# A change to a kernel

A Trainium2 kernel in Tile for eight cores. Each change is traced through the code before it is run; then its result is given, and at the end why.

## The inputs

From the reference program:

~~~python
D_MODEL = 2048
BATCH = 1
SEQ = 256
DEPTH = 1
PLE_DIM = 256
ATTN_HEADS = 8
ATTN_HEAD_DIM = 128
ATTN_BLOCK = 128
MLSTM_HEADS = 4
MLSTM_QK_DIM = 128
MLSTM_V_DIM = 256
MLSTM_CHUNK = 64
CONV_WIDTH = 4
ATTN_WIDTH = ATTN_HEADS * ATTN_HEAD_DIM
MLSTM_QK_WIDTH = MLSTM_HEADS * MLSTM_QK_DIM
MLSTM_WIDTH = MLSTM_HEADS * MLSTM_V_DIM
MIX_WIDTH = ATTN_WIDTH + MLSTM_WIDTH
D_FF = -(-8 * D_MODEL // (3 * 256)) * 256
IN_WIDTHS = (ATTN_WIDTH, ATTN_WIDTH, ATTN_WIDTH, ATTN_HEADS,
             MLSTM_QK_WIDTH, MLSTM_QK_WIDTH, MLSTM_WIDTH, MLSTM_HEADS, MLSTM_HEADS, MLSTM_WIDTH)
IN_COLS = sum(IN_WIDTHS)
EPS = 1e-6
kernel_name = 'fox_mlstm_parallel_hybrid_block'
_first_inputs = setup_float32
_narrow_inputs = setup_float32
~~~

The reference program's inputs, by name, type and shape, before any split over the cores:

~~~text
x: bfloat16 [1, 256, 2048]
p: bfloat16 [1, 1, 256, 256]
w_norm_mix: bfloat16 [1, 2048]
w_in: bfloat16 [1, 2048, 6160]
fox_f_bias: bfloat16 [1, 8]
q_norm_w: bfloat16 [1, 128]
k_norm_w: bfloat16 [1, 128]
mlstm_conv_w: bfloat16 [1, 4, 1024]
mlstm_conv_b: bfloat16 [1, 1024]
mlstm_i_bias: bfloat16 [1, 4]
mlstm_f_bias: bfloat16 [1, 4]
mlstm_out_norm_w: bfloat16 [1, 1024]
w_out: bfloat16 [1, 2048, 2048]
w_norm_ffn: bfloat16 [1, 2048]
w_ffn_gate: bfloat16 [1, 2048, 5632]
w_ffn_up: bfloat16 [1, 2048, 5632]
w_ffn_down: bfloat16 [1, 5632, 2048]
w_norm_ple: bfloat16 [1, 2048]
w_ple_gate: bfloat16 [1, 2048, 2048]
w_ple_proj: bfloat16 [1, 256, 2048]
w_ple_post_norm: bfloat16 [1, 2048]
~~~

## The kernel

This version passes the check below.

~~~python
import concourse.bass as bass
from concourse import mybir
from concourse.replica_groups import get_cc_xor_peer_info, get_hbm_peer
BF = mybir.dt.bfloat16
F32 = mybir.dt.float32
ALU = mybir.AluOpType
ACTF = mybir.ActivationFunctionType
AX = mybir.AxisListType
GROUPS = [list(range(8))]
EPS = 1e-6
QS = 128 ** -0.5
BIG = 1e30
D = 2048
NFF = 704
def input_shard_spec():
    c = ("core_a", "core_b", "hbm")
    q = ("hbm", "core_a", "core_b")
    pair = ("core_a", "core_b")
    return {
        "x": (None, None, "hbm"),
        "w_norm_mix": (None, "hbm"),
        "w_in": (None, "hbm", None),
        "fox_f_bias": (None, c),
        "mlstm_i_bias": (None, pair),
        "mlstm_f_bias": (None, pair),
        "mlstm_out_norm_w": (None, c),
        "w_out": (None, None, q),
        "w_norm_ffn": (None, q),
        "w_ffn_gate": (None, None, c),
        "w_ffn_up": (None, None, c),
        "w_ffn_down": (None, c, None),
        "w_norm_ple": (None, q),
        "w_ple_gate": (None, None, q),
        "w_ple_proj": (None, None, q),
        "w_ple_post_norm": (None, q),
    }
class InOrder:
    def __init__(self, tc, eng):
        self.tc, self.eng, self.last, self.on = tc, eng, None, True
    def __getattr__(self, name):
        fn = getattr(self.eng, name)
        def call(*a, **k):
            one = fn(*a, **k)
            ins = getattr(one, "ins", None)
            if ins is not None:
                if self.on and self.last is not None:
                    self.tc.add_manual_dep(ins, self.last, mybir.DependencyInfo(mybir.DependencyClass.NoSync,
                                                                                mybir.DependencyReason.DATA))
                self.last = ins.name
            return one
        return call
def kernel(tc, ins, outs):
    nc = tc.nc
    out = outs[0][0]
    V, A, PE, GP, SP = nc.vector, nc.scalar, nc.tensor, nc.gpsimd, nc.sync
    with tc.sbuf_pool(name="sb", bufs=1) as sb, tc.sbuf_pool(name="wk", bufs=2) as wk, tc.sbuf_pool(name="ov", bufs=1) as ov, \
            tc.psum_pool(name="ps", bufs=5) as ps, tc.psum_pool(name="pq", bufs=1) as pq, tc.psum_pool(name="pt", bufs=2) as pt:
        def T(name, shape, dt=F32):
            return sb.tile(shape, dt, name=name)
        def O(name, kb, shape, dt=F32):
            return ov.tile(shape, dt, name=name, offset=int(kb * 1024))
        def P(name, shape=(128, 512), dt=F32):
            return ps.tile(list(shape), dt, name=name, tag="acc")
        def PQ(name, shape=(128, 512), dt=F32):
            return pq.tile(list(shape), dt, name=name, tag="own")
        def PT(name, shape, dt=BF):
            return pt.tile(list(shape), dt, name=name, tag="tp")
        mm = PE.matmul
        tsl = [slice(0, 128), slice(128, 256)]
        rvg = T("rvg", [128, 8])
        rvq = [T(f"rvq{t}", [128, 2, 1, 128]) for t in range(2)]
        rvm = [T(f"rvm{t}", [128, 2, 128]) for t in range(2)]
        rvv = [T(f"rvv{t}", [128, 3, 128]) for t in range(2)]
        rvo = [T(f"rvo{t}", [128, 1, 128]) for t in range(2)]
        m1 = [T(f"m1{h}", [128, 256], BF) for h in range(2)]
        e1 = [T(f"e1{h}", [128, 8, 256], BF) for h in range(2)]
        m2 = [T(f"m2{h}", [128, 258 + 4 * h], BF) for h in range(2)]
        e2 = [T(f"e2{h}", [128, 8, 258 + 4 * h], BF) for h in range(2)]
        m3 = [T(f"m3{h}", [128, 8, 256], BF) for h in range(2)]
        e3 = [e1[h][:, :, 0:256] for h in range(2)]
        m4 = [T(f"m4{h}", [128, 258 + 2 * h], BF) for h in range(2)]
        m5 = [T(f"m5{h}", [128, 256], BF) for h in range(2)]
        shared = [rvg[:]] + [r[:] for r in rvq + rvm + rvv + rvo + e1 + e2]
        with tc.collective(replica_groups=GROUPS, shared_outs=shared, sems=21) as cc:
            body(tc, ins, out, T, O, P, PQ, PT, wk, cc, rvg, rvq, rvm, rvv, rvo, m1, e1, m2, e2, m3, e3, m4, m5)
def body(tc, ins, out, T, O, P, PQ, PT, wk, cc, rvg, rvq, rvm, rvv, rvo, m1, e1, m2, e2, m3, e3, m4, m5):
    nc = tc.nc
    GP, SP = nc.gpsimd, nc.sync
    V, A, PE = (InOrder(tc, e) for e in (nc.vector, nc.scalar, nc.tensor))
    mm = PE.matmul
    tsl = [slice(0, 128), slice(128, 256)]
    def swap(i, dst, src, ns=1500):
        for arm in tc.SwitchCoreId([mybir.EngineType.Pool]):
            pr = get_hbm_peer(arm.pa)
            cc.remote_dma(dst, src, remote_sem=cc.sems[i], pid=pr.peer_pid, routing_id=pr.peer_routing_id,
                          dma_engine_mask=pr.peer_dma_mask)
        cc.wait_inc(cc.sems[i], 16, acquire=[dst], expected_ns=ns)
    hist = []
    NOSYNC = mybir.DependencyInfo(mybir.DependencyClass.NoSync, mybir.DependencyReason.DATA)
    SYNC = mybir.DependencyInfo(mybir.DependencyClass.Sync, mybir.DependencyReason.DATA)
    def bulk(dst, src, after=None, depth=4):
        one = SP.dma_start(out=dst, in_=src)
        if hist:
            tc.add_manual_dep(one.ins, hist[-1], NOSYNC)
        if len(hist) >= depth:
            tc.add_manual_dep(one.ins, hist[-depth], SYNC)
        if after is not None:
            tc.add_manual_dep(one.ins, after, SYNC)
        hist.append(one.ins.name)
    xsrc = ins["x"][0].rearrange("(t p) d -> p t d", p=128)
    x = O("x", 24, [128, 2, 1024], BF)
    prm = T("prm", [8, 128], BF)
    bias = T("bias", [128, 3], BF)
    prm2 = T("prm2", [12, 128], BF)
    SP.dma_start(out=x[:, 0, :], in_=xsrc[:, 0, :])
    nc.scalar.dma_start(out=prm[:], in_=ins["w_norm_mix"][0].rearrange("(k p) -> k p", p=128))
    nc.scalar.dma_start(out=x[:, 1, :], in_=xsrc[:, 1, :])
    pid = SP.partition_id()
    j2 = pid // 2
    pidA = nc.scalar.partition_id()
    bA, oA = (pidA + 1) % 2, pidA % 2
    pidV = nc.vector.partition_id()
    jV = pidV // 2
    nc.scalar.preload_act_table_set("natural_log_exp_and_others")
    wsrc = ins["w_in"][0].rearrange("(k p) c -> p k c", p=128)
    wb = {}
    woff = {"aq": 0, "ak": 4, "mq": 8, "mk": 10, "mv": 12, "av": 16, "mo": 20}
    wg = T("wg", [128, 8, 16], BF)
    def load_in(nm, off, n, parts, **how):
        wb[nm] = O("w_" + nm, woff[nm], [128, 8, n], BF)
        m = 8 // parts
        for i in range(parts):
            bulk(wb[nm][:, i * m:(i + 1) * m, :], wsrc[:, i * m:(i + 1) * m, bass.ds(off, n)], **how)
    load_in("aq", j2 * 256, 256, 2)
    for i, goff in enumerate((3072, 5128)):
        SP.dma_start(out=wg[:, :, 8 * i:8 * i + 8], in_=wsrc[:, :, goff:goff + 8])
    load_in("ak", j2 * 256 + 1024, 256, 2)
    load_in("mq", j2 * 128 + 3080, 128, 2)
    load_in("mk", j2 * 128 + 3592, 128, 2)
    load_in("mv", j2 * 256 + 4104, 256, 2)
    load_in("av", j2 * 256 + 2048, 256, 2, depth=2)
    pin = T("pin", [128, 2, 256], BF)
    wpp = T("wpp", [128, 2, 256], BF)
    wo = T("wo", [128, 16, 256], BF)
    wosrc = ins["w_out"][0].rearrange("(k p) c -> p k c", p=128)
    rows = T("rows", [128, 3, 256], BF)
    gsrc = ins["w_ffn_gate"][0].rearrange("(k p) c -> p k c", p=128)
    usrc = ins["w_ffn_up"][0].rearrange("(k p) c -> p k c", p=128)
    wgu = []
    for c0, n in ((0, 384), (384, 320)):
        wgu.append(T(f"wgu{len(wgu)}", [128, 16, 2, n], BF))
    def load_gu(i, k):
        c0, n = ((0, 384), (384, 320))[i]
        bulk(wgu[i][:, k:k + 2, 0, :], gsrc[:, k:k + 2, c0:c0 + n])
        bulk(wgu[i][:, k:k + 2, 1, :], usrc[:, k:k + 2, c0:c0 + n])
    def load_row(i, nm):
        bulk(rows[:, i, :], ins[nm][0:1, :].partition_broadcast(128))
    ident = T("ident", [128, 128])
    with tc.high_priority():
        GP.memset(ident[:], 1.0)
        GP.affine_select(ident[:], ident[:], pattern=[[-1, 128]], compare_op=ALU.is_equal, fill=0.0, base=0,
                         channel_multiplier=1)
    identb = T("identb", [128, 128], BF)
    V.tensor_copy(identb[:], ident[:])
    ones = T("ones", [128, 128])
    V.memset(ones[:], 1.0)
    onesb = T("onesb", [128, 128], BF)
    V.memset(onesb[:], 1.0 / 128)
    onecb = T("onecb", [128, 1], BF)
    V.memset(onecb[:], 1.0)
    zrow = T("zrow", [128, 128])
    V.memset(zrow[:], 0.0)
    epsc = T("epsc", [128, 1])
    V.memset(epsc[:], EPS)
    nhalf = T("nhalf", [128, 8])
    V.memset(nhalf[:], -0.5)
    pidG = GP.partition_id()
    hdG = (pidG // 2) * 128
    for s_ in range(2):
        GP.dma_start(out=prm2[2 + 4 * s_:6 + 4 * s_, :], in_=ins["mlstm_conv_w"][0][:, bass.ds(hdG + 512 * s_, 128)])
        GP.dma_start(out=prm2[10 + s_:11 + s_, :], in_=ins["mlstm_conv_b"][0:1, bass.ds(hdG + 512 * s_, 128)])
    GP.dma_start(out=prm2[0:1, :], in_=ins["q_norm_w"][0:1, :])
    GP.dma_start(out=prm2[1:2, :], in_=ins["k_norm_w"][0:1, :])
    maskp = T("maskp", [128, 128])
    GP.memset(maskp[:], 0.0)
    GP.affine_select(maskp[:], maskp[:], pattern=[[1, 128]], compare_op=ALU.is_ge, fill=BIG, base=0,
                     channel_multiplier=-1)
    maskb = T("maskb", [128, 128], BF)
    GP.memset(maskb[:], 0.0)
    GP.affine_select(maskb[:], maskb[:], pattern=[[-1, 128]], compare_op=ALU.is_ge, fill=-BIG, base=0,
                     channel_multiplier=1)
    up = T("up", [128, 2, 259], BF)
    GP.memset(up[:], 0.0)
    GP.dma_start(out=bias[:, 0:1], in_=ins["fox_f_bias"][0:1, 0:1].partition_broadcast(128))
    GP.dma_start(out=bias[:, 1:2], in_=ins["mlstm_f_bias"][0:1, 0:1].partition_broadcast(128))
    GP.dma_start(out=bias[:, 2:3], in_=ins["mlstm_i_bias"][0:1, 0:1].partition_broadcast(128))
    uext = T("uext", [128, 256])
    nuext = T("nuext", [128, 256])
    GP.memset(uext[:], 1.0)
    GP.affine_select(uext[:, 0:128], uext[:, 0:128], pattern=[[1, 128]], compare_op=ALU.is_ge, fill=0.0, base=0,
                     channel_multiplier=-1)
    onw = T("onw", [128, 128], BF)
    GP.dma_start(out=onw[:], in_=ins["mlstm_out_norm_w"][0:1, :].partition_broadcast(128))
    wu = P("wu")
    for i in range(8):
        mm(wu[:, 0:128], identb[:], identb[:], start=True, stop=True)
    prp = PT("prp", [128, 33])
    PE.transpose(prp[:, 0:8], prm[0:8, :], identb[0:8, 0:8])
    wcol = T("wcol", [128, 8])
    V.tensor_copy(wcol[:], prp[:, 0:8])
    ssx = T("ssx", [128, 2])
    V.scalar_tensor_tensor(m3[0][:, 0:4, :].rearrange("p a b -> p (a b)"), x[:, 0, :], 1.0, x[:, 0, :], ALU.mult, ALU.mult, accum_out=ssx[:, 0:1])
    xhi = O("xhi", 28, [128, 8, 256], BF)
    xlo = O("xlo", 32, [128, 8, 256], BF)
    xt = []
    for i in range(2):
        tp = PT("xt", [128, 4, 256])
        for t in range(2):
            for k in range(4):
                kk = 4 * i + k
                PE.transpose(tp[:, k, tsl[t]], x[:, t, kk * 128:(kk + 1) * 128], identb[:])
        xt.append(tp)
        for k in range(4):
            kk = 4 * i + k
            if i == 0:
                A.activation(xhi[:, kk, :], tp[:, k, :], ACTF.Copy, scale=wcol[:, kk:kk + 1])
            else:
                V.tensor_scalar(xhi[:, kk, :], tp[:, k, :], wcol[:, kk:kk + 1], None, op0=ALU.mult)
    for i in range(2):
        tp = xt[i]
        for k in range(4):
            kk = 4 * i + k
            V.scalar_tensor_tensor(xlo[:, kk, :], tp[:, k, :], wcol[:, kk:kk + 1], xhi[:, kk, :], ALU.mult,
                                   ALU.subtract)
    A.activation(m3[1][:, 0:4, :].rearrange("p a b -> p (a b)"), x[:, 1, :], ACTF.Square, accum_out=ssx[:, 1:2])
    V.tensor_scalar(nuext[:], uext[:], -1.0, None, op0=ALU.mult)
    sg = T("sg", [128, 2, 4])
    go = T("go", [128, 2, 1])
    def proj_gates():
        gp = P("gp")
        for xx in (xhi, xlo):
            if xx is xlo:
                yield
            for t in range(2):
                for k in range(8):
                    mm(gp[:, 16 * t:16 * t + 16], xx[:, k, tsl[t]], wg[:, k, :], start=(t == 0 and xx is xhi and k == 0),
                       stop=(t == 1 and xx is xlo and k == 7))
        gpv = gp[:, 0:32].rearrange("p (t c) -> p t c", t=2)
        V.tensor_copy(sg[:, :, 0:1], gpv[:, :, bass.ds(jV * 2 + (pidV + 1) % 2, 1)])
        V.tensor_copy(sg[:, :, 1:2], gpv[:, :, bass.ds(jV + 12, 1)])
        V.tensor_copy(sg[:, :, 2:3], gpv[:, :, bass.ds(jV + 8, 1)])
        V.tensor_copy(sg[:, :, 3:4], ssx[:].rearrange("p (t c) -> p t c", c=1))
        swap(0, rvg[:], sg[:].rearrange("p t c -> p (t c)"))
        V.tensor_copy(go[:], gpv[:, :, bass.ds(pidV, 1)])
    psq, psm, psv, pso = {}, {}, {}, {}
    def proj_qk(t, i):
        nm = ("aq", "ak")[i]
        if i == 0:
            psq[t] = (P, PQ)[t]("p_qk", [128, 2, 2, 128])
        p_ = psq[t]
        for xx in (xhi, xlo):
            for h in range(2):
                for k in range(8):
                    mm(p_[:, i, h, :], wb[nm][:, k, h * 128:(h + 1) * 128], xx[:, k, tsl[t]],
                       start=(i == 0 and h == 0 and xx is xhi and k == 0), stop=(i == 1 and h == 1 and xx is xlo and k == 7))
                if i == 1 and h == 1 and xx is xlo:
                    s_ = wk.tile([128, 2, 1, 128], F32, name="sq_")
                    A.copy(s_[:], p_[:, :, bass.ds(bA, 1), :])
                    swap(1 + 4 * t, rvq[t][:], s_[:])
                    o_ = psq[t] = wk.tile([128, 2, 1, 128], F32, name="oq_")
                    A.copy(o_[:], p_[:, :, bass.ds(oA, 1), :])
                yield
    def proj_mqk(t):
        p_ = P("p_mqk", [128, 2, 128])
        for i, nm in enumerate(("mq", "mk")):
            for k in range(8):
                mm(p_[:, i, :], wb[nm][:, k, :], xhi[:, k, tsl[t]], start=(k == 0), stop=(k == 7))
            if i == 1:
                s_ = psm[t] = wk.tile([128, 2, 128], F32, name="sm_")
                A.copy(s_[:], p_[:])
                swap(2 + 4 * t, rvm[t][:], s_[:])
            yield
    def proj_v(t):
        p_ = P("p_v", [128, 2, 2, 128])
        for i, nm in enumerate(("mv", "av")):
            for k in range(8):
                mm(p_[:, i, :, :].rearrange("p h c -> p (h c)"), xhi[:, k, tsl[t]], wb[nm][:, k, :], start=(k == 0), stop=(k == 7))
                if k == 3:
                    yield
            if i == 1:
                b_ = psv[t] = wk.tile([128, 2, 2, 1, 128], F32, name="vb_")
                A.copy(b_[:, 0], p_[:, :, bass.ds(bA, 1), :])
                A.copy(b_[:, 1], p_[:, :, bass.ds(oA, 1), :])
                swap(3 + 4 * t, rvv[t][:], b_[:].rearrange("p a b o c -> p (a b o) c")[:, 0:3, :])
            yield
    def proj_o(t):
        p_ = pso[t] = P("p_o", [128, 2, 128])
        for k in range(8):
            mm(p_[:].rearrange("p h c -> p (h c)"), xhi[:, k, tsl[t]], wb["mo"][:, k, :], start=(k == 0), stop=(k == 7))
            if k == 3:
                yield
        s_ = wk.tile([128, 1, 128], F32, name="so_")
        A.copy(s_[:], p_[:, bass.ds(bA, 1), :])
        swap(4 + 4 * t, rvo[t][:], s_[:], None)
        o_ = pso[t] = wk.tile([128, 1, 128], F32, name="oo_")
        A.copy(o_[:], p_[:, bass.ds(oA, 1), :])
        yield
    pc = T("pc", [128, 12])
    wqs = T("wqs", [128, 1])
    hcb = T("hcb", [128, 2])
    dg = T("dg", [128, 8, 128], BF)
    def params():
        prp2 = PT("prp2", [128, 33])
        PE.transpose(prp2[:, 0:12], prm2[:], identb[0:12, 0:12])
        A.copy(pc[:], prp2[:, 0:12])
        V.tensor_scalar(wqs[:], pc[:, 0:1], QS, None, op0=ALU.mult)
        V.tensor_scalar(hcb[:], pc[:, 10:12], -1.0, None, op0=ALU.mult)
        for j in range(8):
            A.activation(dg[:, j, :], identb[:], ACTF.Copy, scale=pc[:, 2 + j:3 + j])
    msx = T("msx", [128, 2])
    emsx = T("emsx", [128, 2])
    rstd = T("rstd", [128, 2])
    nrstd = T("nrstd", [128, 2])
    gt = T("gt", [128, 2, 3])
    lf = T("lf", [128, 2, 2])
    dgr = T("dgr", [128, 2, 128])
    dge = T("dge", [128, 2, 128])
    tmp = {}
    def gates():
        rv = rvg[:].rearrange("p (t c) -> p t c", t=2)
        V.tensor_tensor(msx[:].rearrange("p (t c) -> p t c", c=1), ssx[:].rearrange("p (t c) -> p t c", c=1), rv[:, :, 3:4], ALU.add)
        V.tensor_scalar(msx[:], msx[:], 1.0 / D, EPS, op0=ALU.mult, op1=ALU.add)
        lnx = T("lnx", [128, 2])
        A.activation(lnx[:], msx[:], ACTF.Ln)
        A.activation(rstd[:], lnx[:], ACTF.Exp, scale=-0.5)
        gs_ = tmp["gsum"] = T("gsum", [128, 2, 3])
        V.tensor_tensor(gs_[:, :, 0:1], go[:], rv[:, :, 0:1], ALU.add)
        V.tensor_tensor(gs_[:, :, 1:3], sg[:, :, 1:3], rv[:, :, 1:3], ALU.add)
        V.tensor_scalar(emsx[:], msx[:], EPS, None, op0=ALU.mult)
    def gates2():
        gs_ = tmp["gsum"]
        for t in range(2):
            V.scalar_tensor_tensor(gt[:, t, :], gs_[:, t, :], rstd[:, t:t + 1], bias[:], ALU.mult, ALU.add)
        V.tensor_scalar(nrstd[:], rstd[:], -1.0, None, op0=ALU.mult)
        gab = T("gab", [128, 2, 2])
        A.activation(gab[:], gt[:, :, 0:2], ACTF.Abs)
        gex = T("gex", [128, 2, 2])
        A.activation(gex[:], gab[:], ACTF.Exp, scale=-1.0)
        gln = T("gln", [128, 2, 2])
        A.activation(gln[:], gex[:], ACTF.Ln, bias=1.0)
        for t in range(2):
            V.tensor_scalar(dgr[:, t, :], ident[:], rstd[:, t:t + 1], None, op0=ALU.mult)
            V.tensor_scalar(dge[:, t, :], ident[:], emsx[:, t:t + 1], None, op0=ALU.mult)
        V.scalar_tensor_tensor(lf[:], gt[:, :, 0:2], 0.0, gln[:], ALU.min, ALU.subtract)
    def bc(ap):
        return ap.to_broadcast([128, 128])
    rrow = T("rrow", [128, 256])
    acol = T("acol", [128, 2])
    mrow = T("mrow", [128, 256])
    enm = T("enm", [128, 256])
    enc = T("enc", [128, 2])
    wt = [T("wt0", [128, 1, 128]), T("wt1", [128, 2, 128])]
    def rowscale():
        rrp = P("rrp")
        for t in range(2):
            mm(rrp[:, tsl[t]], ones[:], dgr[:, t, :], start=True, stop=True)
        V.tensor_copy(rrow[:], rrp[:, 0:256])
    ftot = T("ftot", [128, 3])
    def mgates(t):
        ap_ = P("arp")
        f_ = lambda s: bc(lf[:, s, 1:2])
        a, fr = ap_[:, 0:128], ap_[:, 128:256]
        mm(a, f_(t), nuext[:, 0:128], start=True, stop=False)
        mm(a, bc(gt[:, t, 2:3]), ident[:], start=False, stop=True)
        mm(fr, f_(t), uext[:, 0:128], start=True, stop=True)
        mm(ap_[:, 256:257], uext[:, 0:128], lf[:, t, 1:2], start=True, stop=True)
        V.tensor_tensor(acol[:, t:t + 1], gt[:, t, 2:3], ap_[:, 256:257], ALU.subtract)
        tmp["ar", t] = ap_
        mr = mrow[:, tsl[t]]
        if t == 0:
            V.tensor_tensor_scan(mr, a, zrow[:], 0.0, ALU.max, ALU.max)
        else:
            V.tensor_tensor_scan(mr, a, ftot[:, 0:1].to_broadcast([128, 128]), ftot[:, 1:2], ALU.max, ALU.max)
        V.tensor_tensor(wt[t][:, t, :], mr, maskp[:], ALU.add)
        V.tensor_tensor(enm[0:1, tsl[t]], fr[0:1, :], mr[0:1, :], ALU.add)
    def mtotal():
        V.tensor_copy(ftot[:, 0:1], tmp["ar", 0][:, 255:256])
        V.tensor_tensor(ftot[:, 1:2], ftot[:, 0:1], mrow[:, 127:128], ALU.add)
        V.tensor_tensor(ftot[:, 2:3], ftot[:, 0:1], acol[:, 0:1], ALU.add)
    def mgates2(t):
        mr = mrow[:, tsl[t]]
        ap_ = tmp["ar", t]
        A.activation(wt[t][:, t, :], wt[t][:, t, :], ACTF.Exp, scale=-1.0, bias=acol[:, t:t + 1])
        A.activation(enm[0:1, tsl[t]], enm[0:1, tsl[t]], ACTF.Exp, scale=-1.0)
        if t == 1:
            A.activation(wt[1][:, 0, :], mr, ACTF.Exp, scale=-1.0, bias=ftot[:, 2:3])
    def menm(t):
        ap_ = tmp["ar", t]
        mm(ap_[:, 260:261], enm[0:1, tsl[t]], ones[0:1, 0:1], start=True, stop=True)
        V.tensor_copy(enc[:, t:t + 1], ap_[:, 260:261])
    def put_stat(m, c, s_):
        V.tensor_copy(m[:, c:c + 1], s_)
        V.tensor_tensor(m[:, c + 1:c + 2], s_, m[:, c:c + 1], ALU.subtract)
    qk = T("qk", [128, 2, 256])
    def qkn1(t):
        qr = tmp["qr", t] = wk.tile([128, 2, 128], F32, name="qr")
        V.tensor_tensor(qr[:].rearrange("p i (o c) -> p i o c", o=1), psq[t][:], rvq[t][:], ALU.add)
        tmp["gate"] = V.last
        sq = wk.tile([128, 2, 128], BF, name="sq")
        A.activation(sq[:], qr[:], ACTF.Square)
        tmp["sq", t] = sq
    def qkn1b(t):
        sq = tmp["sq", t]
        qp = tmp["qp", t] = P("qp", [128, 2, 128])
        for i in range(2):
            mm(qp[:, i, :], ones[:], dge[:, t, :], start=True, stop=False)
            mm(qp[:, i, :], onesb[:], sq[:, i, :], start=False, stop=True)
    def qkn2(t):
        qr, qp = tmp["qr", t], tmp["qp", t]
        rq = wk.tile([128, 2, 128], F32, name="rq")
        A.activation(rq[:], qp[:], ACTF.Ln)
        A.activation(rq[:], rq[:], ACTF.Exp, scale=-0.5)
        for i in range(2):
            V.scalar_tensor_tensor(qk[:, i, tsl[t]], qr[:, i, :], wqs[:] if i == 0 else pc[:, 1:2], rq[:, i, :],
                                   ALU.mult, ALU.mult)
    vm = T("vm", [128, 2, 257])
    V.memset(vm[:], 1.0)
    va = T("va", [128, 2, 128], BF)
    xs = T("xs", [128, 2, 256], BF)
    def xslice():
        V.tensor_copy(xs[:], x[:, :, bass.ds(jV * 256, 256)])
    def v_sum(t):
        b_ = psv[t][:].rearrange("p a b o c -> p (a b o) c")
        vs = wk.tile([128, 3, 128], F32, name="vs")
        V.tensor_tensor(vs[:, 1:3, :], b_[:, 2:4, :], rvv[t][:, 0:2, :], ALU.add)
        V.tensor_tensor(vs[:, 0, :], b_[:, 0, :], rvv[t][:, 2, :], ALU.add)
        A.activation(vm[:, t, 0:256], vs[:, 0:2, :], ACTF.Copy, scale=rstd[:, t:t + 1])
        A.activation(va[:, t, :], vs[:, 2, :], ACTF.Copy, scale=rstd[:, t:t + 1])
    atn = {}
    def lg1(t):
        n = 128 * (t + 1)
        lp = tmp["lp", t] = P("lp")
        mm(lp[:, 0:n], bc(lf[:, 0, 0:1]), nuext[:, 0:n], start=True, stop=False)
        if t == 1:
            mm(lp[:, 128:256], bc(lf[:, 1, 0:1]), nuext[:, 0:128], start=False, stop=False)
        mm(lp[:, t * 128:n], identb[:], maskb[:], start=False, stop=False)
        mm(lp[:, 0:n], qk[:, 0, tsl[t]], qk[:, 1, 0:n], start=False, stop=True)
    def lg2(t):
        n = 128 * (t + 1)
        lp = tmp["lp", t]
        nmx = wk.tile([128, 1], F32, name="nmx")
        V.tensor_reduce(nmx[:], lp[:, 0:n], axis=AX.X, op=ALU.max, negate=True)
        pr = wk.tile([128, 256], F32, name="pr")
        rs = wk.tile([128, 1], F32, name="rs")
        A.activation(pr[:, 0:n], lp[:, 0:n], ACTF.Exp, bias=nmx[:], accum_out=rs[:])
        tmp["pr", t] = pr, rs
    def lg3(t):
        n = 128 * (t + 1)
        pr, rs = tmp["pr", t]
        V.reciprocal(rs[:], rs[:])
        pb = wk.tile([128, 256], BF, name="pb")
        V.tensor_scalar(pb[:, 0:n], pr[:, 0:n], rs[:], None, op0=ALU.mult)
        atn[t] = pb
    def attn_pt(t):
        pb = atn[t]
        ptt = PT("ptt", [128, 2, 128])
        for s in range(t + 1):
            PE.transpose(ptt[:, s, :], pb[:, s * 128:(s + 1) * 128], identb[:])
        pbt = wk.tile([128, 2, 128], BF, name="pbt")
        V.tensor_copy(pbt[:, 0:t + 1, :], ptt[:, 0:t + 1, :])
        atn[t] = pbt
    def attn_pv(t):
        pbt = atn[t]
        op = P("op")
        for s in range(t + 1):
            mm(op[:, 0:128], va[:, s, :], pbt[:, s, :], start=(s == 0), stop=(s == t))
        A.copy(m1[t][:, 0:128], op[:, 0:128])
    mqk = T("mqk", [128, 2, 256], BF)
    st = [T("st0", [128, 1, 128]), T("st1", [128, 2, 128])]
    def cv1(t):
        us = wk.tile([128, 2, 128], F32, name="us")
        V.tensor_tensor(us[:], psm[t][:], rvm[t][:], ALU.add)
        V.tensor_tensor(up[:, :, 3 + 128 * t:131 + 128 * t], us[:], rrow[:, tsl[t]].rearrange("p (o c) -> p o c", o=1).to_broadcast([128, 2, 128]), ALU.mult)
    def cvz(t):
        zp = tmp["zp", t] = P("zp", [128, 2, 128])
        for i in range(2):
            for j in range(4):
                mm(zp[:, i, :], dg[:, 4 * i + j, :], up[:, i, j + 128 * t:j + 128 * t + 128], start=(j == 0), stop=(j == 3))
    def cv2(t):
        zp = tmp["zp", t]
        th = tmp["th", t] = wk.tile([128, 2, 128], F32, name="th")
        for i in range(2):
            A.activation(th[:, i, :], zp[:, i, :], ACTF.Exp, scale=-1.0, bias=hcb[:, i:i + 1])
        V.tensor_scalar(th[:], th[:], 1e18, None, op0=ALU.min)
        A.activation(th[:], th[:], ACTF.Ln, bias=1.0)
        A.activation(th[:], th[:], ACTF.Exp, scale=-1.0)
    def cv3(t):
        zp, th = tmp["zp", t], tmp["th", t]
        for i in range(2):
            V.scalar_tensor_tensor(mqk[:, i, tsl[t]], zp[:, i, :], pc[:, 10 + i:11 + i], th[:, i, :], ALU.add, ALU.mult)
    def scores(t):
        sp = P("sp", [128, 2, 128])
        for s in range(t + 1):
            mm(sp[:, s, :], mqk[:, 1, tsl[s]], mqk[:, 0, tsl[t]], start=True, stop=True)
        V.scalar_tensor_tensor(st[t][:], sp[:, 0:t + 1, :], QS, wt[t][:], ALU.mult, ALU.mult)
    def nd1(t):
        nd = tmp["nd", t] = P("nd")
        for s in range(t + 1):
            mm(nd[:, 0:257], st[t][:, s, :], vm[:, s, :], start=(s == 0), stop=(s == t))
    def nd2(t):
        nd = tmp["nd", t]
        hd = tmp["hd", t] = wk.tile([128, 8], F32, name="hd")
        V.tensor_scalar(hd[:, 0:1], nd[:, 256:257], -1.0, enc[:, t:t + 1], op0=ALU.mult, op1=ALU.max)
        V.tensor_tensor(hd[:, 1:2], nd[:, 256:257], hd[:, 0:1], ALU.max)
        V.reciprocal(hd[:, 2:3], hd[:, 1:2])
        hsq = wk.tile([128, 256], F32, name="hsq", tag="junk")
        A.activation(hsq[:], nd[:, 0:256], ACTF.Square, scale=hd[:, 2:3], accum_out=hd[:, 3:4])
        A.activation(hd[:, 4:5], hd[:, 3:4], ACTF.Ln, scale=1.0 / 256, bias=epsc[:])
        A.activation(hd[:, 5:6], hd[:, 4:5], ACTF.Exp, scale=-0.5)
        tmp["exp", t] = A.last
    def nd3(t):
        nd, hd = tmp["nd", t], tmp["hd", t]
        V.tensor_tensor(hd[:, 6:7], hd[:, 2:3], hd[:, 5:6], ALU.mult)
        g = tmp["g", t] = wk.tile([128, 128], BF, name="g")
        V.scalar_tensor_tensor(g[:], nd[:, 128:256], hd[:, 6:7], tmp["mog", t][:], ALU.mult, ALU.mult)
    def og1(t):
        mog = tmp["mog", t] = wk.tile([128, 128], F32, name="mog")
        V.tensor_tensor(mog[:].rearrange("p (o c) -> p o c", o=1), pso[t][:], rvo[t][:], ALU.add)
    def og2(t):
        mog = tmp["mog", t]
        A.activation(mog[:], mog[:], ACTF.Exp, scale=nrstd[:, t:t + 1])
    def og3(t):
        mog = tmp["mog", t]
        V.tensor_scalar(mog[:], mog[:], 1e18, None, op0=ALU.min)
        A.activation(mog[:], mog[:], ACTF.Ln, bias=1.0)
        A.activation(mog[:], mog[:], ACTF.Exp, scale=-1.0)
    def og4(t):
        mog = tmp["mog", t]
        V.tensor_tensor(mog[:], mog[:], onw[:], ALU.mult)
    def mout(t):
        gT = PT("gT", [128, 128])
        PE.transpose(gT[:], tmp["g", t][:], identb[:])
        V.tensor_copy(m1[t][:, 128:256], gT[:])
    er = T("er", [128, 2, 256])
    def ebranch():
        ptp = PT("ptp", [128, 2, 256])
        for t in range(2):
            for k in range(2):
                PE.transpose(ptp[:, k, tsl[t]], pin[:, t, k * 128:(k + 1) * 128], identb[:])
        pT = T("pT", [128, 2, 256], BF)
        A.copy(pT[:], ptp[:])
        yield
        for t in range(2):
            ep = P("ep")
            for k in range(2):
                mm(ep[:, 0:256], pT[:, k, tsl[t]], wpp[:, k, :], start=(k == 0), stop=(k == 1))
            A.copy(er[:, t, :], ep[:, 0:256])
            junk2 = wk.tile([128, 256], F32, name="junk2", tag="junk")
            ess = wk.tile([128, 1], F32, name="ess")
            A.activation(junk2[:], er[:, t, :], ACTF.Square, accum_out=ess[:])
            put_stat(m2[1], 258 + 2 * t, ess[:])
    def bcast(i, dst, src):
        cc.remote_dma_broadcast_einops(dst, src, remote_sem=cc.sems[9 + i], repeat="R p f -> S p R f")
        cc.wait_inc(cc.sems[9 + i], 16, acquire=[dst])
    def a2a(i, dst, src):
        n_ = cc.remote_dma_broadcast_einops(dst, src[:], remote_sem=cc.sems[9 + i], rearrange="R p S f -> S p R f")
        cc.wait_inc(cc.sems[9 + i], n_, acquire=[dst])
    def kslot(e, k):
        kb = k // 2
        return e[:, (kb % 4) * 2 + kb // 4, (k % 2) * 128:(k % 2) * 128 + 128]
    def qblk(r):
        return (r % 2) * 4 + r // 2
    def stat(name, ap, cnt, n_, act_=False, after=None):
        r = T(name, [128, n_])
        V.tensor_scalar(r[:], ap, 1.0 / cnt, EPS, op0=ALU.mult, op1=ALU.add)
        if act_:
            A.activation(r[:], r[:], ACTF.Ln)
            A.activation(r[:], r[:], ACTF.Exp, scale=-0.5)
        else:
            one = GP.tensor_tensor(r[:], r[:], nhalf[:, 0:n_], ALU.pow)
            if after is not None:
                tc.add_manual_dep(one.ins, after.ins.name, NOSYNC)
        return r
    x2 = T("x2", [128, 2, 256])
    x2h = T("x2h", [128, 2, 256], BF)
    x2l = T("x2l", [128, 2, 256], BF)
    rb = T("rb", [128, 2, 128])
    def half_out(h):
        e = e1[h]
        pa = tmp["pa", h] = PQ("pa")
        mm(pa[:, 0:256], identb[:], xs[:, h, :], start=True, stop=False)
        for r in range(8):
            mm(pa[:, 0:256], e[:, r, 0:128], wo[:, r, :], start=False, stop=False)
            got = PE.last
        for r in range(8):
            mm(pa[:, 0:256], e[:, r, 128:256], wo[:, 8 + r, :], start=False, stop=(r == 7))
        return got
    def send_x2(h):
        pa = tmp["pa", h]
        tail = send_norm(pa[:, 0:256], rows[:, 0, :], m2[h], True)
        yield
        tail()
        bcast(2 + h, e2[h][:], m2[h][:])
    def keep_x2(h):
        pa = tmp["pa", h]
        A.copy(x2[:, h, :], pa[:, 0:256])
        V.tensor_copy(x2h[:, h, :], x2[:, h, :])
        V.tensor_tensor(x2l[:, h, :], x2[:, h, :], x2h[:, h, :], ALU.subtract)
    def send_norm(src, wrow, m, split=False):
        xw = wk.tile([128, 256], BF, name="xw")
        V.tensor_tensor(xw[:], src, wrow, ALU.mult)
        junk3 = wk.tile([128, 256], F32, name="junk3", tag="junk")
        ss = wk.tile([128, 1], F32, name="ss")
        A.activation(junk3[:], src, ACTF.Square, accum_out=ss[:])
        def tail():
            tp = PT("tp2", [128, 256])
            for i in range(2):
                PE.transpose(tp[:, i * 128:(i + 1) * 128], xw[:, i * 128:(i + 1) * 128], identb[:])
            V.tensor_copy(m[:, 0:256], tp[:])
            put_stat(m, 256, ss[:])
        if split:
            return tail
        tail()
    def rowstat(name, e, after=None):
        s = wk.tile([128, 1], F32, name="s_" + name)
        V.tensor_reduce(s[:], e[:, :, 256:258], axis=AX.XY, op=ALU.add)
        return stat(name, s[:], D, 1, after=after)
    act = O("act", 24, [128, 2, 6, 128], BF)
    def gu_scale(h):
        r2 = rowstat(f"r2{h}", e2[h])
        dgx = tmp["dgx", h] = wk.tile([128, 128], F32, name="dgx")
        V.tensor_scalar(dgx[:], ident[:], r2[:], None, op0=ALU.mult)
    def gu_scale2(h):
        rp = P("rp")
        mm(rp[:, 0:128], ones[:], tmp["dgx", h][:], start=True, stop=True)
        V.tensor_copy(rb[:, h, :], rp[:, 0:128])
    def eweight():
        for t in range(2):
            ess = wk.tile([128, 1], F32, name="ess2")
            V.tensor_reduce(ess[:], e2[1][:, :, 258 + 2 * t:260 + 2 * t], axis=AX.XY, op=ALU.add)
            re = stat(f"re{t}", ess[:], D, 1)
            V.tensor_scalar(re[:], re[:], 0.5, None, op0=ALU.mult)
            V.scalar_tensor_tensor(er[:, t, :], er[:, t, :], re[:], rows[:, 2, :], ALU.mult, ALU.mult)
    def gu_out(h, j, gu):
        gs = wk.tile([128, 2, 128], F32, name="gs")
        sl = wk.tile([128, 128], F32, name="sl")
        V.tensor_tensor(gs[:], gu[:], rb[:, h:h + 1, :].to_broadcast([128, 2, 128]), ALU.mult)
        A.activation(sl[:], gs[:, 0, :], ACTF.Silu)
        V.tensor_tensor(act[:, h, j, :], sl[:], gs[:, 1, :], ALU.mult)
    def gu_head(h):
        e = e2[h]
        held = []
        for j in range(3):
            if j == 2:
                gu_scale(h)
            gu = P("gu", [128, 2, 128])
            held.append(gu)
            for i in range(2):
                for k in range(16):
                    mm(gu[:, i, :], wgu[0][:, k, i, j * 128:(j + 1) * 128], kslot(e, k), start=(k == 0), stop=(k == 15))
                    if k == 7:
                        yield
                if j == 2 and i == 0:
                    gu_scale2(h)
                    gu_out(h, 0, held[0])
                    gu_out(h, 1, held[1])
                yield
        gu_out(h, 2, held[2])
    def gu_last(h):
        e = e2[h]
        w = wgu[1][:].rearrange("p k i c -> p k (i c)")
        gs = wk.tile([128, 5, 128], F32, name="gs5", bufs=1)
        sl = wk.tile([128, 3, 128], F32, name="sl3", bufs=1)
        for i0, i1 in ((0, 2), (2, 5)):
            gu = P("gu", [128, i1 - i0, 128])
            for i in range(i0, i1):
                for k in range(16):
                    mm(gu[:, i - i0, :], w[:, k, i * 128:(i + 1) * 128], kslot(e, k), start=(k == 0), stop=(k == 15))
                    if k == 7:
                        yield
                yield
            V.tensor_tensor(gs[:, i0:i1, :], gu[:], rb[:, h:h + 1, :].to_broadcast([128, i1 - i0, 128]), ALU.mult)
            if i0 == 0:
                A.activation(sl[:, 0:2, :], gs[:, 0:2, :], ACTF.Silu)
            else:
                A.activation(sl[0:64, 2, :], gs[0:64, 2, :], ACTF.Silu)
        lo, hi = slice(0, 64), slice(64, 128)
        for n, (gp_, gi, up_, ui) in enumerate(((lo, 0, hi, 2), (hi, 0, lo, 3), (lo, 1, hi, 3), (hi, 1, lo, 4), (lo, 2, hi, 4))):
            V.tensor_tensor(act[gp_, h, 3 + n // 2, :], sl[gp_, gi, :], gs[up_, ui, :], ALU.mult)
    def down(h, c):
        dp = P("dp")
        for j in range(6):
            kk = 128 if j < 5 else 64
            mm(dp[:], act[0:kk, h, j, :], wd[0:kk, j, c * 512:(c + 1) * 512], start=(j == 0), stop=(j == 5))
        b = c // 2
        j0 = 2 * (c % 2)
        dst = m3[h][:].rearrange("p (j b) f -> p b j f", b=2)[:, b, j0:j0 + 2, :]
        src = dp[:].rearrange("p (j f) -> p j f", j=2)
        if c % 2 == 0:
            A.copy(dst, src)
        else:
            V.tensor_copy(dst, src)
    def down_piece(p):
        for b, s0, s1 in ((0, 0, 4), (1, 0, 2), (1, 2, 4)):
            n = (s1 - s0) * 128
            dp = P("dp")
            for j in range(6):
                kk = 128 if j < 5 else 64
                src = wd[0:kk, j, b * 1024:(b + 1) * 1024].rearrange("q (s f) -> q s f", f=256)[:, s0:s1, p * 128:(p + 1) * 128]
                mm(dp[:, 0:n].rearrange("q (s f) -> q s f", f=128), act[0:kk, 1, j, :], src, start=(j == 0), stop=(j == 5))
            dst = m3[1][:].rearrange("p (j b) f -> p b j f", b=2)[:, b, s0:s1, p * 128:(p + 1) * 128]
            src = dp[:, 0:n].rearrange("q (s f) -> q s f", f=128)
            if s0 == 0:
                A.copy(dst, src)
            else:
                V.tensor_copy(dst, src)
        a2a((5, 10)[p], e3[1][:, :, p * 128:(p + 1) * 128], m3[1][:, :, p * 128:(p + 1) * 128])
    x3 = T("x3", [128, 2, 256])
    ss3 = T("ss3", [128, 2])
    def x3_piece(p):
        c = slice(p * 128, (p + 1) * 128)
        o = p * 130
        xp = P("xp")
        mm(xp[:, 0:128], identb[:], x2h[:, 1, c], start=True, stop=False)
        mm(xp[:, 0:128], identb[:], x2l[:, 1, c], start=False, stop=False)
        for r in range(8):
            mm(xp[:, 0:128], identb[:], e3[1][:, r, c], start=False, stop=(r == 7))
        xw = wk.tile([128, 128], BF, name="xw3")
        V.tensor_tensor(xw[:], xp[:, 0:128], rows[:, 1, c], ALU.mult)
        junk = wk.tile([128, 128], F32, name="junk4", tag="junk")
        ss = wk.tile([128, 1], F32, name="ss4")
        A.activation(junk[:], xp[:, 0:128], ACTF.Square, accum_out=ss[:])
        yield
        tp = PT("tp3", [128, 128])
        PE.transpose(tp[:], xw[:], identb[:])
        V.tensor_copy(m4[1][:, o:o + 128], tp[:])
        put_stat(m4[1], o + 128, ss[:])
        bcast((7, 11)[p], e2[1][:, :, o:o + 130], m4[1][:, o:o + 130])
        A.copy(x3[:, 1, c], xp[:, 0:128])
    ple = {}
    def ple_piece(p):
        e = e2[1]
        o = p * 130
        if p == 0:
            ple[0], ple[1] = PQ("zp3"), P("zp3")
            V.tensor_reduce(ss3[:, 0:1], e[:, :, 128:130], axis=AX.XY, op=ALU.add)
            V.tensor_scalar(ss3[:, 0:1], ss3[:, 0:1], 4.0 / D, 4.0 * EPS, op0=ALU.mult, op1=ALU.add)
        for c in range(2):
            for kb in range(8):
                r = (kb % 4) * 2 + kb // 4
                mm(ple[c][:, 0:128], e[:, r, o:o + 128], wpg[:, 2 * kb + p, c * 128:(c + 1) * 128],
                   start=(p == 0 and kb == 0), stop=(p == 1 and kb == 7))
    def ple_end():
        r3 = T("r31", [128, 1])
        V.tensor_reduce(ss3[:, 1:2], e2[1][:, :, 258:260], axis=AX.XY, op=ALU.add)
        V.tensor_scalar(r3[:], ss3[:, 1:2], 4.0 / D, ss3[:, 0:1], op0=ALU.mult, op1=ALU.add)
        GP.tensor_tensor(r3[:], r3[:], nhalf[:, 0:1], ALU.pow)
        tg = wk.tile([128, 256], F32, name="tg")
        for p in range(2):
            c = slice(p * 128, (p + 1) * 128)
            A.activation(tg[:, c], ple[p][:, 0:128], ACTF.Tanh, scale=r3[:])
            V.tensor_tensor(tg[:, c], tg[:, c], er[:, 1, c], ALU.mult)
            V.tensor_tensor(e1[1][:, 0, c], tg[:, c], x3[:, 1, c], ALU.add)
        send_out(1)
    def half_x3(h):
        V.tensor_reduce(x3[:, h, :], e3[h].rearrange("p r c -> p c r"), axis=AX.X, op=ALU.add)
        V.tensor_tensor(x3[:, h, :], x3[:, h, :], x2[:, h, :], ALU.add)
        tail = send_norm(x3[:, h, :], rows[:, 1, :], m4[h], True)
        yield
        tail()
        bcast(6 + h, e2[h][:, :, 0:258], m4[h][:])
    def half_ple(h):
        e = e2[h]
        zp = tmp["zp2"] = P("zp2")
        for k in range(16):
            mm(zp[:, 0:256], kslot(e, k), wpg[:, k, :], start=(k == 0), stop=(k == 15))
            yield
    def ple_scale(h):
        r3 = tmp["r3", h] = rowstat(f"r3{h}", e2[h])
        V.tensor_scalar(r3[:], r3[:], 0.5, None, op0=ALU.mult)
    def ple_tanh(h):
        tg = tmp["tg", h] = wk.tile([128, 256], F32, name="tg")
        A.activation(tg[:], tmp["zp2"][:, 0:256], ACTF.Tanh, scale=tmp["r3", h][:])
    def ple_out(h):
        tg = tmp["tg", h]
        V.scalar_tensor_tensor(tg[:], tg[:], 1.0, er[:, h, :], ALU.add, ALU.mult)
        V.tensor_tensor(e1[h][:, 0, :], tg[:], x3[:, h, :], ALU.add)
    def send_out(h):
        sem = cc.sems[17 + h]
        for arm in tc.SwitchCoreId([mybir.EngineType.Pool]):
            r = arm.logical % 8
            peers = [get_cc_xor_peer_info(arm.logical - r + i, i, node_id_4=arm.node_id_4) for i in range(8)]
            if r:
                cc.remote_dma(e1[h][:, r, :], e1[h][:, 0, :], remote_sem=sem, pid=peers[r].peer_pid,
                              routing_id=peers[r].peer_routing_id, dma_engine_mask=peers[r].peer_dma_mask)
            else:
                n = sum(bin(p.peer_dma_mask).count("1") for p in peers[1:])
                cc.wait_inc(sem, n, acquire=[e1[h][:, 1:8, :]], expected_ns=1500)
        for b in range(2):
            eng = SP if b == 0 or h == 0 else nc.scalar
            eng.dma_start(out=out[h * 128:(h + 1) * 128, b * 1024:(b + 1) * 1024].rearrange("p (j f) -> p j f", j=4),
                          in_=e1[h][:].rearrange("p (j b) f -> p b j f", b=2)[:, b, :, 0:256])
    def run(g):
        for _ in g:
            pass
    def second():
        for g in (proj_qk(1, 0), proj_qk(1, 1), proj_mqk(1), proj_v(1), proj_o(1)):
            yield from g
    rest = second()
    def fill(n):
        for _ in range(n):
            next(rest, None)
    V.on = A.on = False
    def step(g, n):
        for _ in range(n):
            next(g, None)
    gq, gg = proj_qk(0, 0), proj_gates()
    step(gq, 2)
    step(gg, 1)
    fill(2)
    params()
    run(gq)
    run(gg)
    V.on = A.on = True
    run(proj_qk(0, 1))
    gates()
    run(proj_mqk(0))
    gates2()
    load_in("mo", j2 * 256 + 5136, 256, 2, depth=2)
    for i in range(4):
        bulk(wo[:, 4 * i:4 * i + 4, :], wosrc[:, 4 * i:4 * i + 4, :], depth=3)
    load_row(0, "w_norm_ffn")
    for k in range(0, 16, 2):
        load_gu(0, k)
    bulk(pin[:], ins["p"][0, 0].rearrange("(t p) d -> p t d", p=128))
    bulk(wpp[:], ins["w_ple_proj"][0].rearrange("(k p) c -> p k c", p=128))
    for k in range(0, 16, 2):
        load_gu(1, k)
    load_row(1, "w_norm_ple")
    load_row(2, "w_ple_post_norm")
    gv = proj_v(0)
    step(gv, 2)
    rowscale()
    step(gv, 1)
    qkn1(0)
    run(gv)
    qkn1b(0)
    cv1(0)
    cvz(0)
    qkn2(0)
    cv2(0)
    v_sum(0)
    mgates(0)
    go_ = proj_o(0)
    step(go_, 1)
    mgates2(0)
    cv3(0)
    run(go_)
    lg1(0)
    lg2(0)
    scores(0)
    menm(0)
    og1(0)
    og2(0)
    og3(0)
    lg3(0)
    fill(2)
    nd1(0)
    nd2(0)
    fill(1)
    attn_pt(0)
    og4(0)
    xslice()
    nd3(0)
    fill(1)
    attn_pv(0)
    fill(1)
    mout(0)
    bcast(0, e1[0][:], m1[0][:])
    mtotal()
    fill(1)
    mgates(1)
    mgates2(1)
    fill(3)
    half_out(0)
    sx = send_x2(0)
    next(sx)
    fill(1)
    qkn1(1)
    run(sx)
    fill(2)
    qkn1b(1)
    cv1(1)
    qkn2(1)
    cvz(1)
    cv2(1)
    fill(5)
    menm(1)
    lg1(1)
    cv3(1)
    lg2(1)
    gA = gu_head(0)
    step(gA, 1)
    scores(1)
    lg3(1)
    v_sum(1)
    og1(1)
    og2(1)
    og3(1)
    step(gA, 1)
    attn_pt(1)
    step(gA, 1)
    nd1(1)
    attn_pv(1)
    nd2(1)
    og4(1)
    nd3(1)
    keep_x2(0)
    step(gA, 5)
    mout(1)
    V.on = A.on = False
    bcast(1, e1[1][:], m1[1][:])
    one = nc.scalar.preload_act_table_set("silu_and_others")
    for nm in (A.last, tmp["exp", 1]):
        tc.add_manual_dep(one.ins, nm, NOSYNC)
    wd = O("wd", 0, [128, 6, D], BF)
    dsrc = ins["w_ffn_down"][0]
    for c in range(2):
        for i in range(6):
            kk = 128 if i < 5 else 64
            bulk(wd[0:kk, i, c * 1024:(c + 1) * 1024], dsrc[i * 128:i * 128 + kk, c * 1024:(c + 1) * 1024])
    wpg = O("wpg", 28, [128, 16, 256], BF)
    pgsrc = ins["w_ple_gate"][0].rearrange("(k p) c -> p k c", p=128)
    for i in range(4):
        bulk(wpg[:, 4 * i:4 * i + 4, :], pgsrc[:, 4 * i:4 * i + 4, :])
    eb = ebranch()
    next(eb)
    step(gA, 2)
    run(eb)
    run(gA)
    gA = gu_last(0)
    step(gA, 1)
    half_out(1)
    sx = send_x2(1)
    next(sx)
    step(gA, 2)
    run(sx)
    keep_x2(1)
    run(gA)
    gB = gu_head(1)
    step(gB, 2)
    for c in range(4):
        down(0, c)
    a2a(4, e3[0], m3[0])
    step(gB, 2)
    eweight()
    step(gB, 4)
    gx = half_x3(0)
    next(gx)
    run(gB)
    gB = gu_last(1)
    run(gx)
    run(gB)
    ple_scale(0)
    zp2 = half_ple(0)
    step(zp2, 7)
    down_piece(0)
    V.on = A.on = True
    down_piece(1)
    g0, g1 = x3_piece(0), x3_piece(1)
    next(g0)
    step(zp2, 4)
    run(g0)
    run(zp2)
    ple_tanh(0)
    next(g1)
    run(g1)
    ple_out(0)
    send_out(0)
    ple_piece(0)
    V.tensor_tensor(x3[:, 1, :], x3[:, 1, :], er[:, 1, :], ALU.add)
    wu = P("wu")
    for i in range(12):
        mm(wu[:, 0:128], identb[:], identb[:], start=True, stop=True)
    ple_piece(1)
    ple_end()
~~~

## The check

Each version is built for the chip and then run in the instruction-level simulator with its race detector on. The run must end, and the outputs must be finite and agree with the reference within bounds. A version can fail by a data race, a semaphore race, a deadlock, NaN or inf, wrong values, a read of memory that it has not written, or a refusal by the build. The simulator fills memory that was never written with NaN and refuses most reads of bytes that still belong to an earlier tile. Tile gives a tile its slot at its first write; tiles of one tag take their slots in the order in which the code first writes them, while other ready work may be reordered; a deadlock over slots is found when the kernel is built. The race detector takes semaphore waits and drains, with what follows from them, as order. Queue order serves between TensorE's matmuls and transposes, except in the row-tile case below; on another engine it does not order a compute instruction's write after an earlier compute instruction's read, whatever the distance. It also counts as data races, when nothing orders them, two engines on one PSUM bank and 32-partition quadrant, reads included; two matmuls from different row tiles of one tiling mode into one bank and quadrant; and two Pool instructions in which different Q7 cores both read or both write the same 16 partitions, the cores being counted from each operand's start partition. A wait on an engine's compute instruction covers its earlier compute instructions. Most reads of SBUF or PSUM bytes last written under another tensor's name are refused, padding included.

## Change 1, to the kernel above

~~~diff
--- before.py
+++ after.py
@@ -398,9 +398,8 @@
         ap_ = tmp["ar", t]
         mm(ap_[:, 260:261], enm[0:1, tsl[t]], ones[0:1, 0:1], start=True, stop=True)
         V.tensor_copy(enc[:, t:t + 1], ap_[:, 260:261])
-    def put_stat(m, c, s_):
-        V.tensor_copy(m[:, c:c + 1], s_)
-        V.tensor_tensor(m[:, c + 1:c + 2], s_, m[:, c:c + 1], ALU.subtract)
+    def f32(m, c):
+        return m[..., c:c + 2].bitcast(F32)
     qk = T("qk", [128, 2, 256])
     def qkn1(t):
         qr = tmp["qr", t] = wk.tile([128, 2, 128], F32, name="qr")
@@ -556,9 +555,7 @@
                 mm(ep[:, 0:256], pT[:, k, tsl[t]], wpp[:, k, :], start=(k == 0), stop=(k == 1))
             A.copy(er[:, t, :], ep[:, 0:256])
             junk2 = wk.tile([128, 256], F32, name="junk2", tag="junk")
-            ess = wk.tile([128, 1], F32, name="ess")
-            A.activation(junk2[:], er[:, t, :], ACTF.Square, accum_out=ess[:])
-            put_stat(m2[1], 258 + 2 * t, ess[:])
+            A.activation(junk2[:], er[:, t, :], ACTF.Square, accum_out=f32(m2[1], 258 + 2 * t))
     def bcast(i, dst, src):
         cc.remote_dma_broadcast_einops(dst, src, remote_sem=cc.sems[9 + i], repeat="R p f -> S p R f")
         cc.wait_inc(cc.sems[9 + i], 16, acquire=[dst])
@@ -610,20 +607,18 @@
         xw = wk.tile([128, 256], BF, name="xw")
         V.tensor_tensor(xw[:], src, wrow, ALU.mult)
         junk3 = wk.tile([128, 256], F32, name="junk3", tag="junk")
-        ss = wk.tile([128, 1], F32, name="ss")
-        A.activation(junk3[:], src, ACTF.Square, accum_out=ss[:])
+        A.activation(junk3[:], src, ACTF.Square, accum_out=f32(m, 256))
         def tail():
             tp = PT("tp2", [128, 256])
             for i in range(2):
                 PE.transpose(tp[:, i * 128:(i + 1) * 128], xw[:, i * 128:(i + 1) * 128], identb[:])
             V.tensor_copy(m[:, 0:256], tp[:])
-            put_stat(m, 256, ss[:])
         if split:
             return tail
         tail()
     def rowstat(name, e, after=None):
         s = wk.tile([128, 1], F32, name="s_" + name)
-        V.tensor_reduce(s[:], e[:, :, 256:258], axis=AX.XY, op=ALU.add)
+        V.tensor_reduce(s[:], f32(e, 256), axis=AX.XY, op=ALU.add)
         return stat(name, s[:], D, 1, after=after)
     act = O("act", 24, [128, 2, 6, 128], BF)
     def gu_scale(h):
@@ -637,7 +632,7 @@
     def eweight():
         for t in range(2):
             ess = wk.tile([128, 1], F32, name="ess2")
-            V.tensor_reduce(ess[:], e2[1][:, :, 258 + 2 * t:260 + 2 * t], axis=AX.XY, op=ALU.add)
+            V.tensor_reduce(ess[:], f32(e2[1], 258 + 2 * t), axis=AX.XY, op=ALU.add)
             re = stat(f"re{t}", ess[:], D, 1)
             V.tensor_scalar(re[:], re[:], 0.5, None, op0=ALU.mult)
             V.scalar_tensor_tensor(er[:, t, :], er[:, t, :], re[:], rows[:, 2, :], ALU.mult, ALU.mult)
@@ -651,7 +646,7 @@
         e = e2[h]
         held = []
         for j in range(3):
-            if j == 2:
+            if j == 2 and h == 0:
                 gu_scale(h)
             gu = P("gu", [128, 2, 128])
             held.append(gu)
@@ -728,13 +723,11 @@
         xw = wk.tile([128, 128], BF, name="xw3")
         V.tensor_tensor(xw[:], xp[:, 0:128], rows[:, 1, c], ALU.mult)
         junk = wk.tile([128, 128], F32, name="junk4", tag="junk")
-        ss = wk.tile([128, 1], F32, name="ss4")
-        A.activation(junk[:], xp[:, 0:128], ACTF.Square, accum_out=ss[:])
+        A.activation(junk[:], xp[:, 0:128], ACTF.Square, accum_out=f32(m4[1], o + 128))
         yield
         tp = PT("tp3", [128, 128])
         PE.transpose(tp[:], xw[:], identb[:])
         V.tensor_copy(m4[1][:, o:o + 128], tp[:])
-        put_stat(m4[1], o + 128, ss[:])
         bcast((7, 11)[p], e2[1][:, :, o:o + 130], m4[1][:, o:o + 130])
         A.copy(x3[:, 1, c], xp[:, 0:128])
     ple = {}
@@ -743,7 +736,7 @@
         o = p * 130
         if p == 0:
             ple[0], ple[1] = PQ("zp3"), P("zp3")
-            V.tensor_reduce(ss3[:, 0:1], e[:, :, 128:130], axis=AX.XY, op=ALU.add)
+            V.tensor_reduce(ss3[:, 0:1], f32(e, 128), axis=AX.XY, op=ALU.add)
             V.tensor_scalar(ss3[:, 0:1], ss3[:, 0:1], 4.0 / D, 4.0 * EPS, op0=ALU.mult, op1=ALU.add)
         for c in range(2):
             for kb in range(8):
@@ -752,7 +745,7 @@
                    start=(p == 0 and kb == 0), stop=(p == 1 and kb == 7))
     def ple_end():
         r3 = T("r31", [128, 1])
-        V.tensor_reduce(ss3[:, 1:2], e2[1][:, :, 258:260], axis=AX.XY, op=ALU.add)
+        V.tensor_reduce(ss3[:, 1:2], f32(e2[1], 258), axis=AX.XY, op=ALU.add)
         V.tensor_scalar(r3[:], ss3[:, 1:2], 4.0 / D, ss3[:, 0:1], op0=ALU.mult, op1=ALU.add)
         GP.tensor_tensor(r3[:], r3[:], nhalf[:, 0:1], ALU.pow)
         tg = wk.tile([128, 256], F32, name="tg")
@@ -760,6 +753,8 @@
             c = slice(p * 128, (p + 1) * 128)
             A.activation(tg[:, c], ple[p][:, 0:128], ACTF.Tanh, scale=r3[:])
             V.tensor_tensor(tg[:, c], tg[:, c], er[:, 1, c], ALU.mult)
+        for p in range(2):
+            c = slice(p * 128, (p + 1) * 128)
             V.tensor_tensor(e1[1][:, 0, c], tg[:, c], x3[:, 1, c], ALU.add)
         send_out(1)
     def half_x3(h):
@@ -952,13 +947,16 @@
     for c in range(4):
         down(0, c)
     a2a(4, e3[0], m3[0])
+    V.on = True
     step(gB, 2)
     eweight()
+    gu_scale(1)
     step(gB, 4)
     gx = half_x3(0)
     next(gx)
     run(gB)
     gB = gu_last(1)
+    step(gB, 4)
     run(gx)
     run(gB)
     ple_scale(0)
~~~

### Trace

1. The hunks, in order.
 - `put_stat` is removed; `f32(m, c)` is added, a two-column bf16 slice bitcast to one fp32.
 - `ebranch`: the ScalarE accumulator goes straight into `m2[1]` columns 258..261.
 - `send_norm`: the accumulator goes into column pair 256 of `m`; the tail loses its two VectorE writes. `rowstat` reads one fp32 per rank.
 - `eweight`: reads `e2[1]` pairs 258 and 260 as fp32.
 - `gu_head`: calls `gu_scale` only for h == 0.
 - `x3_piece`: the accumulator goes into `m4[1]` pairs 128 and 258. `ple_piece` and `ple_end` read those pairs in `e2[1]`.
 - `ple_end`: one loop becomes two.
 - Main order: `V.on = True` after `a2a(4, ...)`, `gu_scale(1)` after `eweight()`, `step(gB, 4)` before `run(gx)`.

2. Is every fp32 view aligned and whole? Rows in bf16 elements: `m2[0]` 258, `m2[1]` 262, `m4[0]` 258, `m4[1]` 260; `e2[0]` 8 × 258 = 2064 per partition, `e2[1]` 8 × 262 = 2096. All are even, so the fp32 strides are 129, 131, 130, 1032 and 1048. The starts 128, 256, 258 and 260 are bytes 256, 512, 516 and 520, all multiples of 4. The Trainium skill's SBUF page asks that an operand start at a multiple of its element size, and these do. The view of `m` is [128, 1], the view of `e` is [128, 8, 1]; a reduction over `XY` gives [128, 1] in fp32, so no low-precision sum arises.

3. Does any call of the removed function remain? Its calls were in `ebranch`, `send_norm` and `x3_piece`, and all three are deleted. The tiles `ess`, `ss` and `ss4` had no other reader. `eweight` has its own `ess2`.

4. Who writes each stat before it is sent? `m2[1]` 258..261: `ebranch` for t = 0, 1, finished by `run(eb)` before `send_x2(1)`. `m2[h]` 256..257: the Square in `send_norm`, traced at `next(sx)`; columns 0..255 come from the tail's `V.tensor_copy(m[:, 0:256], tp[:])`, and `bcast(2 + h, ...)` follows. `m4[0]` 256..257: traced at `next(gx)`, sent in `run(gx)`. `m4[1]`: piece 0 writes 0..127 and pair 128, and sends 0..129; piece 1 writes 130..257 and pair 258, and sends 130..259. Every sent byte is written, under its own tile's name.

5. Can ScalarE's pair collide with VectorE's copy into the same tile? Bytes 512..515 lie beside 0..511, and for piece 1 bytes 516..519 beside 260..515. They are disjoint. Piece 1's Square may run while piece 0's broadcast reads bytes 0..259; that is disjoint too.

6. Does the payload survive as bf16? An fp32 low half can look like a bf16 NaN. The broadcast is a copy with bf16 on both sides, so there is no cast, and the DMA page gives memcpy as the default operation. No compute engine reads these columns as bf16: `kslot` stays in 0..255, and `ple_piece` matmuls read `o:o + 128`, that is 0..127 and 130..257. The receivers read whole fp32 pairs. How the simulator treats a NaN-looking bit pattern inside a copy is not in the printed lines.

7. Is the arithmetic the same? Before, a bf16 high part plus a bf16 remainder were summed over 16 values; now 8 fp32 values are summed. The scalings `1.0 / cnt` and `4.0 / D` are untouched, so the result is at least as accurate.

8. Is `tmp["dgx", 1]` set before `gu_scale2(1)`? `gu_head(1)` yields four times per j. Steps 2 + 2 end j = 0; `gu_scale(1)` is then traced; 4 more steps end j = 1. `run(gB)` enters j = 2 and reaches `gu_scale2(h)` after i == 0. The tile exists. For h = 0 the inner call remains. `rowstat` reads `e2[1]`, already awaited after `bcast(1 + 2, ...)` and used by the matmuls.

9. Does `V.on = True` close a cycle? `self.last` is kept up even while off, so the first chained operation follows the last VectorE copy of `down(0, 3)`. The edges all follow trace order. Data edges follow it too, so a cycle needs a slot whose release is traced later than the next tile's first write.
 - Tag `acc`, 5 slots: gu j = 0, 1, 2, then `rp`, then the first `gu` of `gu_last(1)`: five. `rp` is freed by the `rb` copy and the three held gu by `gu_out`, all traced before `gu_last(1)` begins.
 - `step(gB, 4)` ends after i = 1's last yield, before `V.tensor_tensor(gs[...])`. One gu is held while `run(gx)` uses one `tp` slot of two.
 - `gs5` and `sl3`, one buffer each: their h = 0 readers ended in `run(gA)`.
 - `xw`, `junk`, `dgx`, two buffers: no earlier holder is read later than the reuse.

10. Can VectorE's order hang across cores? VectorE now waits for a2a 4 in `half_x3(0)` before the `gu_out(1, ...)` group. Each peer's a2a 4 send needs only `down(0, c)` copies, traced before the chain starts. Then `ple_scale(0)` waits for broadcast 6 before the VectorE copies of `down_piece(0)`. Broadcast 6 needs a2a 4 and the tail, never a2a 5. The GpSimd `pow` operations in `eweight`, `gu_scale(1)` and `ple_scale(0)` need only arrived stats; if one sits behind the wait for a2a 4, it is delayed and not blocked, since no sender of 4 needs it. The dependencies run one way: 4, 6, 5, 7.

11. Are reads of `e2[1]` safe from broadcasts 7 and 11? The old reads are the matmuls of `gu_head(1)` and `gu_last(1)`, `gu_scale(1)` and `eweight`. All are traced before those broadcasts, and with the chain the two VectorE readers come before the `act` writes that a2a 5 and 10 depend on. A peer sends 7 or 11 only after all cores' a2a pieces arrive. This order is stronger than before.

12. Does `ple_end` stay correct? The products for p = 0, 1 write `tg[:, 0:128]` and `tg[:, 128:256]`; the second loop redefines `c` and reads the same slices. `send_out(1)` follows both adds.

13. Weighing. No missing writer, cycle or unordered overlap was found. The riskiest new access is the fp32 view of bf16 columns carried through broadcasts; it is closed by even row lengths and by `f32(e, 256)` reading exactly the pair written by `accum_out=f32(m, 256)`. What remains is how the builder takes the bitcast view and how the simulator takes NaN-looking halves in a copy. The forecast is a pass.

Verdict before the run: it passes the check (chance of passing: 77 in 100).

### Result

The version produced NaN or inf.

~~~text
concourse.bass_interp.WorkerFailure: Worker process crashed during simulation: 4 (exit code 1), 6 (exit code 1), 7 (exit code 1)
Worker 4 raised bass_rust.NonfiniteError: m20_125 has 1 nan elements, 0.0030281007751937986%
(The other workers' errors are in this exception's `raised`, and on stderr.)
~~~

## Trying a fix

The message names `m20_125` with 1 NaN at 0.0030281 %. That is one element of 33024 = 128 × 258, so `m2[0]` was taken whole as bf16. No arithmetic need have failed: `accum_out=f32(m, 256)` puts a 32-bit sum into columns 256 and 257, and the low half of a finite fp32 can have all exponent bits set and a nonzero mantissa, which is a bf16 NaN. Step 6 left this open. The full-width read of the tile as bf16 is `bcast(2 + h, e2[h][:], m2[h][:])`; the check likely fired there. Broadcasts 3, 6, 7 and 11 carry such halves too. A repair can move the same bytes under a dtype in which every element is a real number. All of them pass through `bcast`, so one line mends every place and keeps the fp32 statistics.

~~~diff
--- before.py
+++ after.py
@@ -558,5 +558,5 @@
             A.activation(junk2[:], er[:, t, :], ACTF.Square, accum_out=f32(m2[1], 258 + 2 * t))
     def bcast(i, dst, src):
-        cc.remote_dma_broadcast_einops(dst, src, remote_sem=cc.sems[9 + i], repeat="R p f -> S p R f")
+        cc.remote_dma_broadcast_einops(dst.bitcast(F32), src.bitcast(F32), remote_sem=cc.sems[9 + i], repeat="R p f -> S p R f")
         cc.wait_inc(cc.sems[9 + i], 16, acquire=[dst])
     def a2a(i, dst, src):
~~~

As fp32, each pair of bf16 values takes its exponent from the upper value, so finite bf16 data stays finite, and each statistic is seen whole. Widths 256, 258, 262 and 130 are even, as are the row strides and the start 130; bytes and counts stay the same. The risks are a check that goes by the tile's own dtype, a shared destination refused as a bitcast, or a fault in the new VectorE order. None looks probable; a pass is expected. Chance of passing: 81 in 100.

The patched version passed the check.

The run confirms that no check objects once the statistics travel as fp32; the patched version was not run on a chip. The same bytes move between the same places, so the patch quiets the check and alters no value or order, and nothing of the change is given up. Broadcasts 0 and 1 of `m1` take the fp32 view too, though they hold no statistics. No run tested a broadcast or another hunk alone.

## Why change 1 failed

The deciding rule is a finiteness test of data by the float type under which it is read, copies included. It follows from the message and the passing run together; no printed line states it. Before the change `put_stat` stored two genuine bf16 numbers, a high part and its remainder, so each column was finite under the type of its broadcast.

On a chip the bytes would arrive unchanged, and only the checker objects.

The trace in hindsight. Step 6 held the fault and left it open. It wrote "An fp32 low half can look like a bf16 NaN", then "How the simulator treats a NaN-looking bit pattern inside a copy is not in the printed lines". Step 13 turned that open question into a pass, although the check lists "NaN or inf" as a failure of its own, beside wrong values.

The odds were never worked out. The low half has eight arbitrary mantissa bits in the exponent's place, all set in about one value of 256. With 128 sums per core that gives roughly a 39 % chance per core for `m2[0]` alone, so a clean run on eight cores was improbable. `m2[1]` and `m4` carry further raw sums.

Step 4 established that every sent byte was written, which says nothing about its meaning as bf16. The strides and byte offsets of step 2 held, and the fp32 view in the patched version rests on the same even widths. The passing run showed no second fault behind the first.

To carry over. When a change stores fp32 bits in columns of a bf16 tile, follow every instruction that reads those columns as bf16, copies and broadcasts included, and estimate how many low halves have an all-ones exponent.
